# A change to a kernel

A Trainium2 kernel in raw Bass. Each change is traced through the code before it is run; then its result is given, and at the end why.

## The inputs

From the reference program:

~~~python
D_MODEL = 1024
BATCH = 1
SEQ = 256
DEPTH = 1
CHUNK = 64
N_MEM = 256
EPS = 1e-6
NEG_INF = -1e30
N_NORMS = 6
BRANCH_DIM = D_MODEL // 2
N_BRANCH = 3
HEAD_DIM = 64
A_Q_HEADS = BRANCH_DIM // HEAD_DIM
A_KV_HEADS = 2
A_GROUP = A_Q_HEADS // A_KV_HEADS
A_Q_DIM = A_Q_HEADS * HEAD_DIM
A_KV_DIM = A_KV_HEADS * HEAD_DIM
WINDOW = 128
WINDOW_CHUNKS = WINDOW // CHUNK
ATT_BLOCK = 128
SGU_CHUNK = 128
SGU_GROUPS = 4
SGU_DIM = BRANCH_DIM
SGU_GROUP_DIM = SGU_DIM // SGU_GROUPS
POOL_WINDOWS = (2, 4, 8, 16)
POOL_GROUPS = 4
POOL_DIM = BRANCH_DIM
POOL_GROUP_DIM = POOL_DIM // POOL_GROUPS
IN_SIZES = (A_Q_DIM, A_KV_DIM, A_KV_DIM, SGU_DIM, SGU_DIM, POOL_DIM, N_BRANCH * D_MODEL)
IN_DIM = A_Q_DIM + 2 * A_KV_DIM + 2 * SGU_DIM + POOL_DIM + N_BRANCH * D_MODEL
MEM_HEADS = 4
MEM_HEAD_DIM = 128
MEM_DIM = MEM_HEADS * MEM_HEAD_DIM
D_FF = 4 * D_MODEL
DEPTH_2 = 2
N_A = DEPTH_2 // 2
N_B = DEPTH_2 - N_A
N_HEADS = D_MODEL // HEAD_DIM
N_META = 16
BLOCK = 128
CONV_WIDTH = 3
def setup_inputs(seed=0):
    out = dict(first_inputs(seed))
    for name, value in second_inputs(seed + 1).items():
        if name != "x":
            out[name + "_2"] = value
    return out
def setup_inputs(seed=0):
    import zlib
    import numpy as np
    out = dict(_drawn_inputs(seed))
    spreads = {}
    factors = {'attn_sinks': 8.0,
     'norm_mix_g_2': 5.196,
     'norm_ffn_g_2': 4.959,
     'ffn_conv_b_2': 8.0,
     'rw_w1_2': 8.0,
     'rw_w2_2': 8.0,
     'rw_a0_2': 4.356,
     'rw_a1_2': 4.645,
     'rw_a2_2': 4.725,
     'rw_lnx_g_2': 64.0,
     'rw_lnx_b_2': 64.0,
     'kv_norm_g_2': 26.658,
     'final_norm_g_2': 8.082}
    for name, (base, spread) in spreads.items():
        noise = np.random.default_rng([zlib.crc32(name.encode()), seed]).standard_normal(out[name].shape)
        drawn = base * np.exp(spread * noise) if base else spread * noise
        out[name] = __import__('jax').numpy.asarray(drawn.astype(out[name].dtype))
    for name, factor in factors.items():
        out[name] = (out[name] * factor).astype(out[name].dtype)
    return out
~~~

## The kernel

This version passes the check below. Parts that the changes do not touch are left out, as marked.

~~~python
from contextlib import ExitStack
from dataclasses import dataclass
import numpy as np
import concourse.bass as bass
from concourse import mybir
ALU = mybir.AluOpType
ACT = mybir.ActivationFunctionType
F32 = mybir.dt.float32
AX_X = mybir.AxisListType.X
P = 128
D = 1024
KT = D // P
S = 256
META = 16
L = S + META
RING = 8
BLK = 8 * P
# ... lines 18 to 20 left out
GB = 4
N_QKV, N_SU, N_SV, N_PC, N_GATE = 6, 4, 4, 4, 24
# ... lines 23 to 26 left out
STREAM = [("in", N_IN), ("branch", 12), ("out", 8), ("mem_kv", 8), ("mem_q", 4), ("mem_o", 4),
# ... lines 28 to 32 left out
FIRST = {}
_n = 0
for _name, _count in STREAM:
    FIRST[_name] = _n
    _n += _count
N_BLOCKS = _n
COLS = {}
# ... lines 40 to 44 left out
    COLS[_name] = _n
    _n += _count
N_COLS = _n
# ... lines 48 to 83 left out
    at, n = {}, 0
    for k, v in parts.items():
        at[k] = (n, n + v.shape[1])
# ... lines 87 to 91 left out
        self.eng, self.sem, self.n, self.loop = eng, sem, 0, None
# ... lines 93 to 103 left out
        self.sem, self.names, self.next = sem, names.split(), 0
# ... lines 105 to 108 left out
    def wait(self, eng, name, it=None):
# ... lines 110 to 113 left out
        self.sem, self.at, n = sem, {}, 0
# ... lines 115 to 117 left out
    def wait(self, eng, name, n=1):
        eng.wait_ge(self.sem, self.at[name] + n)
@dataclass
class Seven:
    first: int
    t: int
    groups: list
    banks: tuple
    place: dict
    i0: int
    n: int
    off: int
    own: bool
    step: int = 1
    pair0: int = 0
    group0: int = 0
    sums0: int = 0
    def block(self, i, g=0):
        return self.first + 2 * (len(self.groups) * i + g)
    def pair(self, i):
        return self.pair0 + (i - self.i0) // self.step
    def group(self, i, g):
        return self.group0 + len(self.groups) * ((i - self.i0) // self.step) + g
    def pairs(self):
        return range(self.i0, self.n, self.step)
    def turn(self, i):
        return i // self.step % 2
    def taken(self, i):
        return self.off + 2 * (i - 2 * self.step + 1)
class Space:
    def __init__(self, tensor, width):
        self.t, self.width, self.at = tensor, width, 0
# ... lines 150 to 161 left out
def program(nc, stream, x_t, mem_t, meta_t, cols_d, consts_d, sinks_d, ws_t, b_sp, w_pool,
            w1_d, a1_d, g1_d, w2_d, a2_d, g2_d, out_t):
    with ExitStack() as ctx:
        def sem(name):
            return ctx.enter_context(nc.semaphore(name))
        ring = ctx.enter_context(nc.sbuf_tensor("ring", [P, RING, BLK], F32))
        consts = ctx.enter_context(nc.sbuf_tensor("consts", [P, CONSTS.shape[1]], F32))
        cols = ctx.enter_context(nc.sbuf_tensor("cols", [P, N_COLS], F32))
        res = ctx.enter_context(nc.sbuf_tensor("res", [P, KT, L], F32))
        small = ctx.enter_context(nc.sbuf_tensor("small", [P, 64], F32))
        rs = ctx.enter_context(nc.sbuf_tensor("rs", [P, L], F32))
# ... lines 173 to 175 left out
        ps = ctx.enter_context(nc.psum_tensor("ps", [P, 8, 512], F32))
# ... lines 177 to 194 left out
        qkv = one.take(N_QKV, S)
# ... lines 196 to 207 left out
        merged = one.take(KT, S)
        memn = one.take(KT, S)
        sq_at = one.at
        sq = one.take(KT, S)
# ... lines 212 to 231 left out
        assert sums_at + 4096 <= gates_at
        XSUM = {"down": [arena[:, a:a + 2048].rearrange("p (k t) -> p k t", k=FF // 2)
                         for a in (sums_at, sums_at + 2048, free_at)]}
# ... lines 235 to 241 stand in the diff
        init_done = sem("init_done")
        x_scaled, mem_added = sem("x_scaled"), sem("mem_squares_added")
        ld_cols, ld_rest = sem("ld_cols"), sem("ld_rest")
        ev = {}
        for name in ("qfirst", "qkvs", "gate", "branch", "out", "mem_k", "mem_v", "mem_q", "up", "down"):
            ev[name] = sem("ev_" + name)
        sqd, summed, rooted, normed = sem("squared"), sem("summed"), sem("rooted"), sem("normed")
# ... lines 249 to 269 left out
        T2 = L // 2
        K0 = META - 4
        L2 = L - K0
        def tokens(name):
            return slice(K0 if name in ("sb_q", "sb_o", "ffb_up", "ffb_down", "ffb") else 0, L)
        def compact(buf):
            n = buf.shape[1]
            return buf.rearrange("p n t -> p (n t)")[:, 0:n * L2].rearrange("p (n t) -> p n t", n=n)
        ORDER = (1, 6, 7, 4, 5, 2, 3)
        SPLIT = {1: (0, 0), 6: (0, 1), 7: (1, 0), 4: (1, 1), 5: (2, 0), 2: (2, 1), 3: (3, 0)}
        WIDE = {7: (0, 0), 5: (0, 1), 4: (1, 0), 3: (1, 1), 1: (2, 0), 6: (2, 1), 2: (2, 2)}
# ... lines 281 to 284 left out
        for name, y, sums in (("gate", Seven(FIRST["in"] + 18, P, [4], (0, 2), TIGHT, 0, GATES, 0, True), 1),
                              ("upq", Seven(FIRST["up"], P, [4], (3, 0), WIDE_UP, UH // 2, FF // 2, -UH, True), 1),
                              ("down", Seven(FIRST["down"], P, [4] * 4, (4, 0), SPLIT, 0, 4, 0, True), 4),
                              ("rw_o", Seven(FIRST["rw_o"], T2, [4], (0, 4), SPLIT, 1, 4, GB, True), 1),
# ... lines 289 to 296 stand in the diff
            y.pair0, y.group0, y.sums0 = n_pairs, n_groups, n_sums
            SEVEN[name] = y
# ... lines 299 to 301 left out
            bank, at = y.place[p]
            return ps[:, y.banks[y.turn(i)] + bank, at * y.t:(at + more) * y.t]
# ... lines 304 to 310 stand in the diff
            eng.wait_ge(landed[b % RING], v if it is None else it * 16 + v)
        two = Space(arena, width)
# ... lines 313 to 315 left out
        bb, k2 = bk[:, 0], bk[:, 1]
# ... lines 317 to 323 left out
        two.at = 4 * KT * L
        twa, twa_back, tg1_first, tg0 = two.take(L), two.take(L), two.take(L), s16b
        two.at = lora_at
# ... lines 327 to 334 left out
        two.at = lora_at
# ... lines 336 to 338 left out
        two.at = lora_at + KT * (64 + 64 + 160) + 4 * D + 4 * KT * L
        en = two.take(KT, L)
        dec = two.take(KT, NC)
        two.at = chunk_at
# ... lines 343 to 349 left out
        two.at = lw_at
# ... lines 351 to 354 left out
        hf = three.take(KT, L)
# ... lines 356 to 358 left out
        hq = three.take(KT, L)
        kT, vT, qT, oT = [three.take(KT, L) for _ in range(4)]
        uu = three.take(4, L)
        at = KT * L * 3 + 4 * L + F2 * L
# ... lines 363 to 370 left out
        at = KT * L * 7 + 4 * L + F2 * L
# ... lines 372 to 378 left out
        at = three.at
# ... lines 380 to 382 left out
        square_x = [[arena[:, at + (4 * b + n) * 4 * T2:at + (4 * b + n + 1) * 4 * T2].rearrange("p (k t) -> p k t", k=4)
                     for n in range(4)] for b in range(2)]
        at += 32 * T2
# ... lines 386 to 392 stand in the diff
        SRC["gate"] = SRC["upq"] = h.rearrange("p (k b) t -> p k b t", b=2)
        XSUM["upq"] = [arena[:, y1_at + 512 * n:y1_at + 512 * (n + 1)].rearrange("p (k t) -> p k t", k=4)
# ... lines 395 to 397 left out
        XSUM["gate"] = [merged.rearrange("p n t -> p (n t)")[:, 512 * n:512 * (n + 1)].rearrange(
# ... lines 399 to 406 left out
            return x[:, :, 0, 0:t], x[:, :, 0, t:2 * t], x[:, :, 1, 0:t], x[:, :, 1, t:2 * t]
        def x_summed_quarters(name):
# ... lines 409 to 420 stand in the diff
            ev[name] = sem("ev_" + name)
        ld_l = sem("ld_lora")
# ... lines 423 to 469 left out
        hq_scaled, final = sem("queries_scaled"), sem("final_slices")
        k_z, k_vt, k_vk, k_abs, k_exp, k_ln, k_zr, k_l1, k_l, k_sfx, k_arg, k_w, k_o, k_od = [
# ... lines 472 to 474 left out
        def second_sync(sp):
            for i in range(4):
                sp.wait_ge(final, i + 1)
                sp.dma_start(out_t[:, 2 * i:2 * i + 2, :], hf[:, 2 * i:2 * i + 2, META:L]).then_inc(stored, 16)
            sp.wait_ge(stored, 16 * 4)
        def second_tensor(pe, mm, tiles, total):
            def squares_at(i):
                if i < 3:
                    pe.wait_ge(sq_part, i + 1)
                else:
                    pe.wait_ge(sqd, 5)
# ... lines 486 to 553 left out
            def value_block(n, at, freed):
                tiles("rw_v", FIRST["rw_v"] + n, 1, xm[2], L, j0=n)
                if n == 0:
                    act2m.wait(pe, "tg1_moved")
                lora_out(16 + n, beside(at), freed, g2s, tg0[:, :], g2t, tg1[0:32, :])
# ... lines 559 to 592 left out
            def first_outputs(j, part, freed, g0, slices):
# ... lines 594 to 601 left out
                if freed:
                    last.then_inc(used, 1)
# ... lines 604 to 612 left out
            pe.sem_inc(ev["rw_o"], GB)
# ... lines 614 to 620 left out
            def ffn(name, i, before):
                up, down = name + "_up", name + "_down"
                pe.sem_inc(ev[up], GB)
                pe.wait_ge(ev[before], GB + 6)
                for m in range(F2):
# ... lines 626 to 630 left out
                    for s in (2 * m, 2 * m + 1):
# ... lines 632 to 643 left out
                        last.then_inc(used, 1)
# ... lines 645 to 647 left out
                seven_products(pe, mm, down, lambda: pe.wait_ge(ev[up], GB + 2 * F2))
            ffn("ffa", 0, "rw_o")
            pe.wait_ge(ev["ffa_up"], GB + 2 * F2)
            pe.sem_inc(ev["sb_k"], GB)
            pe.wait_ge(ev["ffa_down"], 6)
            tiles("sb_k", FIRST["sb_k"], 2, hf, L, bank0=4, norm=lambda k: pe.wait_ge(res_scaled, 8 + k + 1),
                  after=lambda: total_of(1, 7))
# ... lines 655 to 665 stand in the diff
            pe.wait_ge(k_od, KT)
            pe.sem_inc(ev["sb_o"], GB)
            tiles("sb_o", FIRST["sb_o"], 2, compact(oT), L2)
            seven_products(pe, mm, "sb_o")
            ffn("ffb", 2, "sb_o")
            total_of(3, 4)
        def seven_products(pe, mm, name, second=None, only=None, within=None):
            y = SEVEN[name]
            b11, b12, b21, b22 = x_quarters(name)
            t1, t2, t3, t4 = x_summed_quarters(name)
            x_of = {1: b11, 2: b21, 3: b22, 4: t4, 5: t1, 6: t2, 7: t3}
            lead, end = [{y.place[p][0]: p for p in order} for order in (ORDER[::-1], ORDER)]
            for i in y.pairs() if only is None else (only,):
                if y.taken(i) > 0:
                    pe.wait_ge(ev[name], y.taken(i))
                if second and i == y.i0 + 1:
                    second()
                for g, n in enumerate(y.groups):
                    b, done = y.block(i, g), 4 * y.group(i, g)
                    s1, s2, s3, s4 = [WSUM[name][y.group(i, g) % 2][:, x] for x in range(4)]
                    a11, a12, a21, a22 = w_quarters(b)
                    w_of = {1: a11, 2: a12, 3: s4, 4: a22, 5: s1, 6: s2, 7: s3}
                    arrived(pe, b)
                    arrived(pe, b + 1)
# ... lines 690 to 697 stand in the diff
                        bank = y.place[p][0]
                        for l in range(n):
                            last = mm(product_at(y, i, p), w_of[p][:, l, :], x_of[p][:, 4 * g + l, :],
                                      g == 0 and l == 0 and p == lead[bank],
                                      g == len(y.groups) - 1 and l == n - 1 and p == end[bank])
                        if g == len(y.groups) - 1 and p in (6, 4, 2):
                            last.then_inc(products, 1)
                    last.then_inc(used, 2)
# ... lines 706 to 711 left out
        def weight_sums(dve, tt, name, i, g):
# ... lines 713 to 718 left out
            if y.step == 1 and (b - 4 >= y.block(y.i0) or not y.own):
                dve.wait_ge(used, b - 2)
            elif i >= y.i0 + 2 * y.step:
                dve.wait_ge(used, y.block(i - 2 * y.step + 1))
# ... lines 723 to 728 left out
        def x_sums(link, tt, name, at=slice(None)):
            b11, b12, b21, b22 = [x[:, at, :] for x in x_quarters(name)]
            t1, t2, t3, t4 = [x[:, at, :] for x in x_summed_quarters(name)]
            link(tt(t1, b12, b11, ALU.subtract))
            link(tt(t2, b22, t1, ALU.subtract))
            tt(t3, b22, b12, ALU.subtract)
            tt(t4, b21, t2, ALU.subtract).then_inc(x_summed, 1)
        def seven_vector(dve, tt, name, quads, then=None, ready=1):
            y = SEVEN[name]
            work = [(name, i, g) for i in range(y.i0, y.n) for g in range(len(y.groups))]
            if then:
                work.append((then, SEVEN[then].i0, 0))
            for at, (_, i, g) in enumerate(work):
                if ready <= at + 1 < len(work):
                    weight_sums(dve, tt, *work[at + 1])
                if g == 0 and at and at < len(work) - bool(then):
                    quads(i - 1)
            quads(y.n - 1)
        def chunk_tensor(pe, mm):
# ... lines 748 to 751 left out
            def grams(c):
                for hq in range(2):
                    if c == 0 and hq == 0:
                        pe.wait_ge(scan_fed, 1)
                    if c:
                        pe.wait_ge(gram_masked, 4 * (c - 1) + 2 * hq + 2)
# ... lines 758 to 976 left out
            spread_a(2)
            spread_a(3)
# ... lines 979 to 996 stand in the diff
                last = nc.tensor.transpose(ps[0:KW[n], 7, n * P:(n + 1) * P], vT[:, u, n * P:n * P + KW[n]], ident)
            last.then_inc(k_vt, 1)
        def stick_tensor(pe, mm, t):
# ... lines 1000 to 1005 stand in the diff
                    pe.wait_ge(k_arg, u)
                for e in range(2):
                    for i in range(3):
                        last = mm(ps[:, 4 + e, ZC[i]:ZC[i] + L - Q0[i]], const("after")[0:KW[i], :],
                                  ll[b][0:KW[i], e, ZC[i]:ZC[i] + L - Q0[i]], True, i == 2)
                        for j in range(i + 1, 3):
                            w, at = L - Q0[j], ZC[i] + Q0[j] - Q0[i]
                            last = mm(ps[:, 4 + e, at:at + w],
                                      const("ones")[0:KW[j], :], ll[b][0:KW[j], e, ZC[j]:ZC[j] + w], False, j == 2)
                last.then_inc(k_sfx, 1)
# ... lines 1016 to 1028 stand in the diff
                        r = slice(64 * p, 64 * p + 64)
                        last = mm(ps[r, 6, Q0[i] - K0:L2], vk2[0:KW[i], b, i, r],
                                  ee[u % 3][0:KW[i], p, ZC[i]:ZC[i] + L - Q0[i]], i == 0, i == 2)
                last.then_inc(k_o, 1)
        def load_lora(act):
            for dst, src in ((wa_now[:, :, 0:64], w1_d), (wa_now[:, :, 64:P], a1_d), (g1s, g1_d), (w2s[0:64, :], w2_d), (a2s[64:P, :], a2_d),
                             (g2s, g2_d[0:P, :]), (g2t[0:32, :], g2_d[P:160, :])):
                act.dma_start(dst, src).then_inc(ld_l, 16)
        def second_scalar(act, link, f, root):
            cp = nc.scalar.copy
            for i in range(4):
                act.wait_ge(res_up, i + 1)
                f(xm[0][:, 2 * i:2 * i + 2, :], res[:, 2 * i:2 * i + 2, :], ACT.Square).then_inc(
# ... lines 1042 to 1063 left out
            def value_kept(n):
                act.wait_ge(used, FIRST["rw_v"] + n + 1)
# ... lines 1066 to 1078 left out
            act.wait_ge(used, FIRST["rw_k"] + 8)
# ... lines 1080 to 1092 left out
                lora_kept(16 + n, 4 + (17 + n) % GB)
            chunk_scalar(act)
            residual_scalar(act, f, "rw_o", ("ffn_g", 0), seven=1)
# ... lines 1096 to 1102 stand in the diff
                stick_scalar(act, f, t)
            residual_scalar(act, f, "sb_o", ("ffn_g", 8), seven=1)
            ffn_scalar(act, f, root, "ffb", 1, 12)
            residual_scalar(act, f, "ffb_down", ("fin_g", 0), seven=0)
            root(4, L2, which=13)
        def residual_scalar(act, f, name, gain, seven):
            for j in range(KT):
# ... lines 1110 to 1113 left out
                f(sqb[:, j, at], res[:, j, at], ACT.Square).then_inc(res_sq, 1)
                f(hf[:, j, at], res[:, j, at], ACT.Copy, scale=col(gain[0], gain[1] + j)).then_inc(res_scaled, 1)
        def ffn_scalar(act, f, root, name, layer, which):
# ... lines 1117 to 1121 left out
            for m in range(F2):
                if m % 2:
                    keep_first_product(act, name + "_up", m)
                for s in (2 * m, 2 * m + 1):
                    act.wait_ge(ev[name + "_up"], GB + s + 1)
                    act.wait_ge(ffm, m0 + m + 1)
                    f(cu[:, s % 4, :], uu[:, s % 4, :], ACT.Identity, scale=cols[:, wc + s:wc + s + 1],
                      bias=cols[:, bc + s:bc + s + 1]).then_inc(ffc, 1)
                act.wait_ge(conv_done, layer * 2 * F2 + 2 * m + 1)
                f(cu[:, (2 * m) % 4, :], cu[:, (2 * m) % 4, :], ACT.Silu).then_inc(ffs, 1)
        def chunk_scalar(act):
            f, cp = nc.scalar.activation, nc.scalar.copy
            def turn(c):
                if c < NC - 1:
# ... lines 1136 to 1138 left out
                    for p in range(2):
                        src = ps[:, 6 + p, :].rearrange("p (q j) -> p q j", q=KT)
# ... lines 1141 to 1167 left out
            def squared_a(i):
                y_pe.wait(act, "centred_a", i + 1)
                f(y_sq[:, 2 * i:2 * i + 2, PART_A], ps[:, BANK_A[i], 0:2 * TA].rearrange("p (n t) -> p n t", n=2),
                  ACT.Square).then_inc(y_act.sem, 1)
# ... lines 1172 to 1189 left out
            f(y_sq[:, :, PART_B], ps[:, 0, :].rearrange("p (n t) -> p n t", n=KT), ACT.Square).then_inc(y_act.sem, 1)
# ... lines 1191 to 1205 left out
        def second_vector(dve, link, v, tt, stt, ts, inverse_root, take):
            cpv = v.tensor_copy
# ... lines 1208 to 1315 left out
            def add_to_res(name, i):
                for j in range(2):
                    dve.wait_ge(used, FIRST[name] + j + 1)
                    at = tokens(name)
                    tt(res[:, j, at], res[:, j, at], gps(j % GB, L - at.start), ALU.add).then_inc(ev[name], 1)
            def quads_to_res(name, i, which, queries=False):
# ... lines 1322 to 1346 left out
                dve.wait_ge(used, y.block(i + 1))
# ... lines 1348 to 1352 left out
                if queries:
# ... lines 1354 to 1356 left out
                    if i == 3:
                        last.then_inc(hq_scaled, 1)
            def quads_scaled(name, i, dst):
                y = SEVEN[name]
                q = QUADS[name][y.turn(i)]
                p1, u2, uv = q[:, 0, 0:y.t], q[:, 1, 0:y.t], q[:, 2:4, 0:y.t]
                quarters = dst.rearrange("p a (b t) -> p (a b) t", b=2)
                two = lambda p: product_at(y, i, p, 2).rearrange("p (a t) -> p a t", a=2)
                dve.wait_ge(used, y.block(i + 1))
                dve.wait_ge(p1_kept, y.pair(i) + 1)
                link(tt(u2, p1, product_at(y, i, 6), ALU.add))
                tt(quarters[:, 2, :], p1, product_at(y, i, 2), ALU.add)
                link(tt(uv, two(7), over(u2, 2), ALU.add))
                tt(quarters[:, 0:4:3, :], uv, two(4), ALU.add)
                link(tt(quarters[:, 1, :], uv[:, 0, :], product_at(y, i, 5), ALU.add))
                at = tokens(name) if name == "sb_q" else slice(0, 2 * y.t)
                tt(dst, dst, over(rs[:, at], 2), ALU.mult).then_inc(ev[name], 2)
# ... lines 1374 to 1383 left out
            seven_vector(dve, tt, "ffa_down", lambda i: quads_to_res("ffa_down", i, 1, queries=True), ready=2)
            weight_sums(dve, tt, "sb_k", 1, 0)
            dve.wait_ge(res_scaled, 8 * 2)
            x_sums(link, tt, "sb_k")
            inverse_root(11, L)
# ... lines 1389 to 1398 stand in the diff
            dve.wait_ge(k_od, KT)
            x_sums(link, tt, "sb_o")
            weight_sums(dve, tt, "sb_o", 1, 0)
            add_to_res("sb_o", 2)
            seven_vector(dve, tt, "sb_o", lambda i: quads_to_res("sb_o", i, 2))
# ... lines 1404 to 1411 left out
            for i in range(4):
                part = hf[:, 2 * i:2 * i + 2, META:L]
                tt(part, part, over(rs[:, META - K0:L2], 2), ALU.mult).then_inc(final, 1)
        def ffn_vector(dve, link, tt, stt, name, layer, quads_scaled):
# ... lines 1416 to 1419 left out
            dve.sem_inc(ffm, 2)
            up, down = name + "_up", name + "_down"
            for m in range(F2):
# ... lines 1423 to 1426 left out
                else:
                    for s in (2 * m, 2 * m + 1):
                        dve.wait_ge(used, b + s + 1)
                        tt(uu[:, s % 4, :], gps(3 + 4 * (s % 2), width), rs[:, 0:width], ALU.mult).then_inc(ev[up], 1)
# ... lines 1431 to 1449 left out
        def chunk_vector(dve, link, v, tt, cpv, gate_a, variance, inverse):
# ... lines 1451 to 1453 left out
            def grams(c):
                for hq in range(2):
                    dve.wait_ge(gram_ready, 2 * c + hq + 1)
# ... lines 1457 to 1566 left out
            lower(4)
            variance("a", 7, PART_A, TA)
            inverse("a", PART_A)
# ... lines 1570 to 1576 stand in the diff
                for i in range(3):
                    q0 = Q0[i] - i * P
                    at = slice(ZC[i], ZC[i] + KW[i] - q0)
                    stt(out=zs[b][:, :, at], in0=z[:, :, at], scalar=0.125, in1=over(const("strict_neg")[:, q0:KW[i]], 2),
                        op0=ALU.mult, op1=ALU.add)
                for i in range(2):
                    at = slice(ZC[i] + KW[i] - (Q0[i] - i * P), ZC[i + 1])
                    last = ts(zs[b][:, :, at], z[:, :, at], 0.125, None, ALU.mult)
# ... lines 1585 to 1600 stand in the diff
                stt(out=ll[b], in0=ll[b], scalar=-1.0, in1=e, op0=ALU.mult, op1=ALU.subtract).then_inc(k_l, 1)
# ... lines 1602 to 1609 stand in the diff
                with sp.Fori(0, turns) as i:
                    for b in range(b0, b0 + RING):
                        sp.wait_ge(used, i * RING + (b - RING + 1))
                        sp.dma_start(ring[:, b % RING, :], stream[bass.ds(i * RING + b, 1)].rearrange(
                            "o p c -> p (o c)")).then_inc(landed[b % RING], 16)
                for b in range(b0 + turns * RING, b1):
                    sp.wait_ge(used, b - RING + 1)
                    sp.dma_start(ring[:, b % RING, :], stream[b]).then_inc(landed[b % RING], 16)
            def in_pairs(name):
                y = SEVEN[name]
                per = len(y.groups)
                for i in range(4):
                    for g in range(per):
                        for r in range(2):
                            b = y.block(i, g) + r
# ... lines 1625 to 1632 stand in the diff
            assert b0 == N_BLOCKS
            second_sync(sp)
        @block.tensor
        def _(pe):
            def mm(out, lhs, rhs, start=True, stop=True):
                return nc.tensor.matmul(out, lhs, rhs, start=start, stop=stop)
            def tiles(name, b0, n, rhs, t, j0=0, norm=None, bank0=0, after=None):
                e = ev[name]
                def body(s, it=None):
                    b, j = b0 + s, j0 + s
                    arrived(pe, b, it)
                    pe.wait_ge(e, j + 1 if it is None else it * RING + (j + 1))
# ... lines 1645 to 1651 left out
                    last.then_inc(used, 1)
# ... lines 1653 to 1667 left out
            def total(bank, src, n, t, which, matrix="mean", squares=None):
                for k in range(n):
                    if squares:
# ... lines 1671 to 1676 stand in the diff
            pe.wait_ge(sqd, 1)
            pe.wait_ge(ld_c, 16)
            total(0, sq, KT, S, "in")
# ... lines 1680 to 1704 left out
            pe.wait_ge(sqd, 3)
# ... lines 1706 to 1727 left out
            pe.wait_ge(ld_s, 16 * 5)
# ... lines 1729 to 1737 left out
            pe.wait_ge(init_done, 2)
# ... lines 1739 to 1754 left out
            pe.sem_inc(ev["branch"], GB)
            for at, u in enumerate(ARMS):
# ... lines 1757 to 1761 left out
                src = (ya, yb, yc)[u % 3]
# ... lines 1763 to 1766 left out
                if at % 6 == 2:
                    last.then_inc(used, 1)
# ... lines 1769 to 1836 left out
            def mem_out(hh, j0, j1):
                for j in range(j0, j1):
# ... lines 1839 to 1845 left out
                    if hh and j % 2:
                        last.then_inc(used, 1)
# ... lines 1848 to 1854 left out
            def up_half(j, hh):
# ... lines 1856 to 1863 left out
                if hh:
                    last.then_inc(used, 1)
# ... lines 1866 to 1879 left out
            def total_hf():
# ... lines 1881 to 1883 left out
                mm(ps[:, 7, 0:S], const("mean"), sq[:, 1, :], False, True).then_inc(tail_pe.sem, 1)
            pe.sem_inc(ev["up"], GB)
# ... lines 1886 to 1891 left out
            def total_yf(tiles_of):
                for k in tiles_of:
                    if k < 7:
                        pe.wait_ge(y1_sq, max(k + 1, 6))
                    else:
                        pe.wait_ge(sqd, 4)
                    last = mm(ps[:, 6, 0:S], const("mean"), sq[:, k, :], k == 0, k == KT - 1)
                return last
            for i in range(4):
                seven_products(pe, mm, "down", lambda: pe.wait_ge(ev["upq"], FF - UH), only=i,
# ... lines 1902 to 1907 left out
        def _(act):
            link = Chain(act, act_chain)
            f = nc.scalar.activation
# ... lines 1911 to 1920 stand in the diff
            act.dma_start(consts[:, 3 * P:], consts_d[:, 3 * P:]).then_inc(ld_rest, 16)
            act.dma_start(xr, x_t).then_inc(ld_rest, 16)
            for dst, src in ((sink_sb, sinks_d), (wst, ws_t), (wpl, w_pool), (bsp, b_sp.to_broadcast([P, 512])),
                             (res[:, :, 0:META], meta_t)):
                act.dma_start(dst, src).then_inc(ld_s, 16)
            b = FIRST["in"]
            for j in range(4, 18):
                if j == 10:
                    act.wait_ge(ld_m, 16)
                    f(y1, memn, ACT.Square).then_inc(sqd, 1)
                act.wait_ge(used, b + j + 1)
                src = ps[:, j % GB, 0:S]
                if j < 6:
                    f(qkv[:, j, :], src, ACT.Copy).then_inc(ev["qkvs"], 1)
                elif j < 14:
                    f((su if j < 10 else sv)[:, (j - 6) % 4, :], src, ACT.Gelu_apprx_tanh).then_inc(ev["qkvs"], 1)
                else:
                    f(pcp[:, j - 14, META:L], src, ACT.Copy).then_inc(ev["qkvs"], 1)
# ... lines 1939 to 1981 left out
            def squares_of_y(j0, j1):
                for j in range(j0, j1):
                    if j % 2 == 0:
                        keep_first_product(act, "down", j // 2)
                    act.wait_ge(ev["down"], j + 1)
                    f(sq[:, j, :], y1[:, j, :], ACT.Square).then_inc(y1_sq if j < 7 else sqd, 1)
# ... lines 1988 to 1991 left out
            def square(dst, src):
                f(dst, src, ACT.Square).then_inc(tail_act.sem, 1)
            for j in range(KT):
# ... lines 1995 to 1997 left out
                f(y1[:, j, :], y1[:, j, :], ACT.Copy, scale=col("g_norm", 8 + j)).then_inc(tail_act.sem, 1)
            b = FIRST["mem_kv"]
            def keep_keys(j):
                act.wait_ge(used, b + j + 1)
# ... lines 2002 to 2004 left out
            for i in range(4):
                tail_dve.wait(act, "res_out", i + 1)
                for k in (2 * i, 2 * i + 1):
                    f(h[:, k, :], xr[:, k, :], ACT.Copy, scale=col("g_norm", 16 + k)).then_inc(tail_act.sem, 1)
# ... lines 2009 to 2017 left out
            act.wait_ge(used, FIRST["mem_kv"] + 8)
# ... lines 2019 to 2032 left out
            def root_ym(hh):
                act.wait_ge(summed, 6 + hh)
                f(rs[:, HALVES[hh]], ps[:, 6 + hh, 0:P], ACT.Sqrt, bias=eps_c).then_inc(rooted, 1)
            def scaled_hf(hh):
                for k in range(KT):
                    tail_dve.wait(act, ("res_ym0", "res_ym1")[hh], k // 4 + 1)
                    f(h[:, k, HALVES[hh]], xr[:, k, HALVES[hh]], ACT.Copy,
                      scale=col("g_norm", 32 + k)).then_inc(tail_act.sem, 1)
# ... lines 2041 to 2054 left out
            for s in range(UH):
                act.wait_ge(used, b + s + 1)
# ... lines 2057 to 2066 left out
            act.wait_ge(sqd, 4)
# ... lines 2068 to 2071 left out
        def _(dve):
# ... lines 2073 to 2075 left out
            def inverse_root(which, t):
                dve.wait_ge(rooted, which)
                link(v.reciprocal(rs[:, 0:t], rs[:, 0:t]))
            def residual_yf():
                inverse_root(8, S)
                for i in range(4):
                    c = slice(2 * i, 2 * i + 2)
# ... lines 2083 to 2096 stand in the diff
                c = slice(2 * i, 2 * i + 2)
                tt(h[:, c, :], hu[:, c, :], over(rs[:, 0:S], 2), ALU.mult).then_inc(norm_part if i < 3 else normed, 1)
            for j in range(4):
                dve.wait_ge(used, FIRST["in"] + j + 1)
                tt(qkv[:, j, :], ps[:, 4 + j, 0:S], rs[:, 0:S], ALU.mult).then_inc(ev["qfirst"], 1)
# ... lines 2102 to 2105 left out
            def gate_quads(i):
# ... lines 2107 to 2110 left out
                dve.wait_ge(used, y.block(i + 1))
# ... lines 2112 to 2121 left out
            dve.wait_ge(ld_s, 16 * 5)
            v.memset(wst[64:P, :, 0:64], 0.0)
            link(v.memset(pcp[:, :, 0:META], 0.0))
            dve.wait_ge(ld_m, 16)
            dve.wait_ge(sqd, 2)
            link(tt(memn, memn, col_wide("g_mem", 0, KT, S), ALU.mult))
            inverse_root(2, S)
            tt(memn, memn, over(rs[:, 0:S], KT), ALU.mult).then_inc(normed0, 1)
            v.memset(win_a[:, :, 0:META], 0.0)
            v.memset(win_b[:, :, 0:META], 0.0).then_inc(init_done, 1)
            dve.wait_ge(ld_rest, 32)
            for r in range(2):
# ... lines 2134 to 2147 left out
                if r == 0:
# ... lines 2149 to 2151 left out
                    tt(tmp, sv, sv, ALU.mult).then_inc(sqd, 1)
# ... lines 2153 to 2168 left out
            tt(sv, sv, over(rs[:, 0:S], 4), ALU.mult).then_inc(arms_dve.sem, 1)
# ... lines 2170 to 2185 left out
            for at, u in enumerate(ARMS):
# ... lines 2187 to 2191 left out
                src, g = ps[:, at % GB, 0:S], gates[:, 8 * br + n, :]
# ... lines 2193 to 2334 left out
        def _(pool):
# ... lines 2336 to 2352 left out
            for k in range(4):
                src = (win_a, win_b)[k % 2]
# ... lines 2355 to 2396 left out
def kernel(**a):
# ... lines 2398 to 2409 left out
    both = lambda w: w.reshape(*w.shape[:-1], 2, F2, P).swapaxes(-3, -2).reshape(w.shape)
# ... lines 2411 to 2422 left out
    stream = np.concatenate([parts[name] for name, _ in STREAM])
    cw, cb = both(a["ffn_conv_w_2"]), both(a["ffn_conv_b_2"])
    cols = np.concatenate(columns(
# ... lines 2426 to 2430 left out
    ins = {
        "stream": stream, "x_t": feature_tiles(a["x"][0]), "mem_t": feature_tiles(a["mem"][0]),
        "meta_t": feature_tiles(a["meta_tokens_2"]), "cols": np.ascontiguousarray(cols),
        "consts": CONSTS, "sinks": np.tile(a["attn_sinks"], (P, 1)),
        "ws_t": np.ascontiguousarray(a["w_spatial"][0].transpose(2, 0, 1)),
        "b_sp": a["b_spatial"][0].reshape(1, 512),
# ... lines 2437 to 2448 left out
~~~

## The check

Each version is built for the chip and then run in the instruction-level simulator with its race detector on. The run must end, and the outputs must be finite and agree with the reference within bounds. A version can fail by a data race, a semaphore race, a deadlock, NaN or inf, wrong values, a read of memory that it has not written, or a refusal by the build. The simulator fills memory that was never written with NaN and refuses most reads of bytes that still belong to an earlier tile.

## Change 1, to the kernel above

~~~diff
--- before.py
+++ after.py
@@ -235,7 +235,8 @@
         WSUM = {"down": [arena[:, a:a + 2048].rearrange("p (n k m) -> p n k m", n=4, k=4)
                          for a in (free_at + 2048, keys_at)]}
         QUADS = {"down": [arena[:, 512 * i:512 * (i + 1)].rearrange("p (n t) -> p n t", n=4) for i in range(2)]}
-        ld_c, ld_x, ld_m, ld_s = sem("ld_consts"), sem("ld_x"), sem("ld_mem"), sem("ld_small")
+        ld_c, ld_m, ld_s = sem("ld_consts"), sem("ld_mem"), sem("ld_small")
+        ld_x, ld_gains = [sem(f"ld_x{i}") for i in range(4)], sem("ld_gains")
         landed = [sem(f"landed{i}") for i in range(RING)]
         used = sem("blocks_used")
         act_chain, dve_chain, pool_chain = sem("act_chain"), sem("dve_chain"), sem("pool_chain")
@@ -289,8 +290,7 @@
                               ("ffa_up", Seven(FIRST["ffa_up"], T2, [4], (0, 4), WIDE, 1, F2, GB, True, 2), 1),
                               ("ffa_down", Seven(FIRST["ffa_down"], T2, [4, 4, 3], (4, 0), SPLIT, 0, 4, 0, True), 6),
                               ("sb_k", Seven(FIRST["sb_k"], T2, [4], (4, 0), WIDE, 1, 4, GB, True), 1),
-                              ("sb_v", Seven(FIRST["sb_v"], T2, [4], (4, 0), WIDE, 0, 4, GB, False), 0),
-                              ("sb_q", Seven(FIRST["sb_q"], L2 // 2, [4], (4, 0), WIDE, 0, 4, GB, False), 1),
+                              ("sb_q", Seven(FIRST["sb_v"], L2 // 2, [4], (4, 0), WIDE, 0, 4, GB, False), 2),
                               ("sb_o", Seven(FIRST["sb_o"], L2 // 2, [4], (0, 4), SPLIT, 1, 4, GB, True), 1),
                               ("ffb_up", Seven(FIRST["ffb_up"], L2 // 2, [4], (0, 4), WIDE, 1, F2, GB, True, 2), 1),
                               ("ffb_down", Seven(FIRST["ffb_down"], L2 // 2, [4, 4, 3], (4, 0), SPLIT, 0, 4, 0, True), 6)):
@@ -304,7 +304,6 @@
         def w_quarters(b):
             lower, upper = [ring[:, x % RING, :].rearrange("p (k c m) -> p k c m", k=4, c=2) for x in (b, b + 1)]
             return upper[:, :, 0, :], upper[:, :, 1, :], lower[:, :, 0, :], lower[:, :, 1, :]
-        SHARED = {"sb_v": 0}
         products, w_summed, p1_kept, x_summed = sem("products"), sem("weights_summed"), sem("p1_kept"), sem("x_summed")
         def arrived(eng, b, it=None):
             v = 16 * (b // RING + 1)
@@ -386,7 +385,7 @@
         square_q = [arena[:, at + 4 * T2 * n:at + 4 * T2 * (n + 1)].rearrange("p (n t) -> p n t", n=4)
                     for n in range(2)]
         assert at + 8 * T2 <= width
-        for n, (name, x) in enumerate((("rw_o", bb), ("sb_k", hf), ("sb_v", hf), ("sb_q", hq[:, :, K0:L]), ("sb_o", compact(oT)),
+        for n, (name, x) in enumerate((("rw_o", bb), ("sb_k", hf), ("sb_q", hq[:, :, K0:L]), ("sb_o", compact(oT)),
                                        ("ffa_up", hf), ("ffb_up", hf[:, :, K0:L]))):
             SRC[name] = x.rearrange("p (k b) t -> p k b t", b=2)
             XSUM[name], WSUM[name], QUADS[name] = square_x[name == "sb_q"], square_w, square_q
@@ -409,12 +408,15 @@
             t = [x[:, :, 0:SEVEN[name].t] for x in XSUM[name]]
             return t if len(t) == 4 else (t[0], t[1], x_quarters(name)[1], t[2])
         four = Space(arena, width)
+        four.at = KT * L
         Q0 = [K0, P, 2 * P]
         ZW = sum(L - q for q in Q0)
         zs, ll, ee = [[four.take(2, ZW) for _ in range(n)] for n in (2, 2, 3)]
         vk2 = four.take(2, 3, P)
         assert four.at <= KT * L * 2 + 4 * L + F2 * L
         ZC = [0, L2, L2 + L - P]
+        def value_block(j):
+            return FIRST["sb_v"] + KT + j
         KW = [P, P, META]
         for name in ("upq", "rw_r", "rw_k", "rw_v", "lora", "exp_kk", "exp_rk", "rw_o", "ffa_up", "ffa_down",
                      "sb_k", "sb_v", "sb_q", "sb_o", "ffb_up", "ffb_down"):
@@ -655,11 +657,9 @@
             pe.wait_ge(ev["ffa_down"], 8)
             seven_products(pe, mm, "sb_k")
             pe.wait_ge(ev["sb_k"], GB + 6)
-            pe.sem_inc(ev["sb_v"], GB)
-            seven_products(pe, mm, "sb_v", lambda: pe.wait_ge(ev["sb_k"], GB + 8))
-            pe.wait_ge(ev["sb_v"], GB + 6)
             pe.sem_inc(ev["sb_q"], GB)
-            seven_products(pe, mm, "sb_q", lambda: pe.wait_ge(ev["sb_v"], GB + 8))
+            seven_products(pe, mm, "sb_q", lambda: pe.wait_ge(ev["sb_k"], GB + 8))
+            value_tile(pe, mm, 0)
             pe.wait_ge(ev["sb_q"], GB + 8)
             for t in range(KT + 2):
                 stick_tensor(pe, mm, t)
@@ -690,8 +690,8 @@
                     if within and g == 2:
                         within()
                     if i == y.i0:
-                        pe.wait_ge(x_summed, y.sums0 + {"down": g + 1, "ffa_down": 2 * g + 2, "ffb_down": 2 * g + 2
-                                                        }.get(name, SHARED.get(name, 1)))
+                        pe.wait_ge(x_summed, y.sums0 + {"down": g + 1, "ffa_down": 2 * g + 2, "ffb_down": 2 * g + 2,
+                                                        "sb_q": 2}.get(name, 1))
                     for p in ORDER:
                         if p in (6, 7, 3):
                             pe.wait_ge(w_summed, done + {6: 2, 7: 3, 3: 4}[p])
@@ -979,18 +979,25 @@
         def keep_busy(pe, mm, n):
             for _ in range(n):
                 mm(ps[:, 6, L:512], const("ones"), consts[:, 0:512 - L])
+        def value_tile(pe, mm, j):
+            b = value_block(j)
+            arrived(pe, b)
+            if j >= 2:
+                pe.wait_ge(ev["sb_v"], j - 1)
+            for k in range(KT):
+                last = mm(ps[:, 3 - j % 2, 0:L], ring[:, b % RING, k * P:(k + 1) * P], hf[:, k, :], k == 0, k == KT - 1)
+            last.then_inc(used, 1)
         def z_products(pe, mm, u):
-            b = u % 2
-            if u >= 2:
-                pe.wait_ge(k_zr, u - 1)
+            if u >= 1:
+                pe.wait_ge(k_zr, u)
             for i in range(3):
                 for p in range(2):
                     r = slice(64 * p, 64 * p + 64)
-                    last = mm(ps[0:KW[i], 2 * b + p, ZC[i]:ZC[i] + L - Q0[i]], kT[r, u, i * P:i * P + KW[i]],
+                    last = mm(ps[0:KW[i], p, ZC[i]:ZC[i] + L - Q0[i]], kT[r, u, i * P:i * P + KW[i]],
                               compact(qT)[r, u, Q0[i] - K0:L2])
             last.then_inc(k_z, 1)
-            if u == 1:
-                keep_busy(pe, mm, 10)
+        def turn_values(pe, u):
+            pe.wait_ge(ev["sb_v"], u + 1)
             if u >= 1:
                 pe.wait_ge(k_vk, u)
             for n in range(3):
@@ -1000,6 +1007,7 @@
             u, b = t - 1, (t - 1) % 2
             if t == 0:
                 z_products(pe, mm, 0)
+                value_tile(pe, mm, 1)
             if 0 <= u < KT:
                 pe.wait_ge(k_l, u + 1)
                 if u >= 1:
@@ -1016,13 +1024,14 @@
             if t + 1 < KT:
                 z_products(pe, mm, t + 1)
             if 0 <= u < KT:
+                turn_values(pe, u)
+                if t + 1 < KT:
+                    value_tile(pe, mm, t + 1)
+                else:
+                    keep_busy(pe, mm, 4)
                 pe.wait_ge(k_vk, u + 1)
-                if u == 0:
-                    keep_busy(pe, mm, 6)
                 if u >= 1:
                     pe.wait_ge(k_od, u)
-                if u >= KT - 2:
-                    keep_busy(pe, mm, 4)
                 pe.wait_ge(k_w, u + 1)
                 for i in range(3):
                     for p in range(2):
@@ -1096,7 +1105,7 @@
             ffn_scalar(act, f, root, "ffa", 0, 10)
             residual_scalar(act, f, "ffa_down", ("kv_g", 0), seven=0)
             root(7, L, which=11)
-            for name in ("sb_k", "sb_v", "sb_q"):
+            for name in ("sb_k", "sb_q"):
                 for i in range(SEVEN[name].i0, 4):
                     keep_first_product(act, name, i)
             for t in range(KT + 2):
@@ -1389,10 +1398,12 @@
             for j in range(2):
                 dve.wait_ge(used, FIRST["sb_k"] + j + 1)
                 tt(kT[:, j, :], gps(4 + j), rs[:, 0:L], ALU.mult).then_inc(ev["sb_k"], 1)
-            seven_vector(dve, tt, "sb_k", lambda i: quads_scaled("sb_k", i, kT[:, 2 * i:2 * i + 2, :]), then="sb_v")
-            dve.wait_ge(hq_scaled, 1)
-            x_sums(link, tt, "sb_q")
-            seven_vector(dve, tt, "sb_v", lambda i: quads_scaled("sb_v", i, vT[:, 2 * i:2 * i + 2, :]), then="sb_q")
+            def keys_and_sums(i):
+                quads_scaled("sb_k", i, kT[:, 2 * i:2 * i + 2, :])
+                if i < 3:
+                    dve.wait_ge(hq_scaled, 1)
+                    x_sums(link, tt, "sb_q", slice(2 * i - 2, 2 * i))
+            seven_vector(dve, tt, "sb_k", keys_and_sums, then="sb_q")
             seven_vector(dve, tt, "sb_q", lambda i: quads_scaled("sb_q", i, compact(qT)[:, 2 * i:2 * i + 2, :]))
             for t in range(KT + 2):
                 stick_vector(dve, t, tt, stt, ts, cpv)
@@ -1570,7 +1581,7 @@
         def stick_vector(dve, t, tt, stt, ts, cpv):
             b, c, e = t % 2, (t - 1) % 2, ee[t % 3]
             if t < KT:
-                z = ps[:, 2 * b:2 * b + 2, 0:ZW]
+                z = ps[:, 0:2, 0:ZW]
                 dve.wait_ge(k_z, t + 1)
                 if t >= 2:
                     dve.wait_ge(k_w, t - 1)
@@ -1585,16 +1596,19 @@
                 last.then_inc(k_zr, 1)
                 dve.wait_ge(k_zr, t + 1)
                 ts(ll[b], zs[b], 0.0, None, ALU.max).then_inc(k_l1, 1)
-                dve.wait_ge(k_vt, t + 1)
-                if t >= 2:
-                    dve.wait_ge(k_o, t - 1)
-                cpv(vk2[:, b], ps[:, 7, 0:3 * P].rearrange("p (a b) -> p a b", a=3)).then_inc(k_vk, 1)
             if t >= 2:
                 dve.wait_ge(k_o, t - 1)
                 cpv(compact(oT)[:, t - 2, :], ps[:, 6, 0:L2]).then_inc(k_od, 1)
+            if t < KT:
+                dve.wait_ge(used, value_block(t) + 1)
+                tt(vT[:, t, :], ps[:, 3 - t % 2, 0:L], rs[:, 0:L], ALU.mult).then_inc(ev["sb_v"], 1)
             if 1 <= t <= KT:
                 dve.wait_ge(k_sfx, t)
                 tt(zs[c], zs[c], ps[:, 4:6, 0:ZW], ALU.add).then_inc(k_arg, 1)
+                dve.wait_ge(k_vt, t)
+                if t >= 3:
+                    dve.wait_ge(k_o, t - 2)
+                cpv(vk2[:, c], ps[:, 7, 0:3 * P].rearrange("p (a b) -> p a b", a=3)).then_inc(k_vk, 1)
             if t < KT:
                 dve.wait_ge(k_ln, t + 1)
                 dve.wait_ge(k_l1, t + 1)
@@ -1602,8 +1616,12 @@
         block = ctx.enter_context(nc.Block())
         @block.sync
         def _(sp):
-            sp.dma_start(cols[:], cols_d).then_inc(ld_cols, 16)
-            for b in range(RING):
+            gains = COLS["g_norm"] + 8
+            sp.dma_start(cols[:, 0:gains], cols_d[:, 0:gains]).then_inc(ld_gains, 16)
+            sp.dma_start(ring[:, 0, :], stream[0]).then_inc(landed[0], 16)
+            sp.dma_start(merged[:, 6:8, :], x_t[:, 6:8, :]).then_inc(ld_x[3], 16)
+            sp.dma_start(cols[:, gains:], cols_d[:, gains:]).then_inc(ld_cols, 16)
+            for b in range(1, RING):
                 sp.dma_start(ring[:, b, :], stream[b]).then_inc(landed[b], 16)
             def in_order(b0, b1):
                 turns = (b1 - b0) // RING
@@ -1625,8 +1643,17 @@
                             sp.wait_ge(used, b - RING + 1)
                             sp.dma_start(ring[:, b % RING, :], stream[y.first + per * (2 * i + r) + g]
                                          ).then_inc(landed[b % RING], 16)
+            def queries_ahead_of_values():
+                order = [FIRST[name] + j for name in ("sb_q", "sb_v") for j in range(KT)]
+                for b, src in enumerate(order, FIRST["sb_v"]):
+                    sp.wait_ge(used, b - RING + 1)
+                    sp.dma_start(ring[:, b % RING, :], stream[src]).then_inc(landed[b % RING], 16)
             b0 = RING
             for name in ("down", "ffa_down", "ffb_down"):
+                if name == "ffb_down":
+                    in_order(b0, FIRST["sb_v"])
+                    queries_ahead_of_values()
+                    b0 = FIRST["sb_o"]
                 in_order(b0, FIRST[name])
                 in_pairs(name)
                 b0 = SEVEN[name].block(4)
@@ -1671,6 +1698,9 @@
                         slice_done(sq_part, sqd, squares, k)
                     last = mm(ps[:, bank, 0:t], const(matrix), src[:, k, :], k == 0, k == n - 1)
                 last.then_inc(summed, 1)
+            pe.wait_ge(init_done, 1)
+            for _ in range(5):
+                mm(ps[:, 0, 0:S], qkv[:, 5, 0:P], qkv[:, 5, :])
             pe.sem_inc(ev["qfirst"], GB)
             pe.sem_inc(ev["qkvs"], GB)
             tiles("qfirst", FIRST["in"], 1, hu, S, bank0=4, norm=lambda k: pe.wait_ge(x_scaled, k // 2 + 1))
@@ -1911,10 +1941,13 @@
             def root(bank, t, scale=1.0, which=0):
                 act.wait_ge(summed, which)
                 f(rs[:, 0:t], ps[:, bank, 0:t], ACT.Sqrt, bias=eps_c, scale=scale).then_inc(rooted, 1)
-            act.dma_start(merged, x_t).then_inc(ld_x, 16)
+            for i in range(3):
+                act.dma_start(merged[:, 2 * i:2 * i + 2, :], x_t[:, 2 * i:2 * i + 2, :]).then_inc(ld_x[i], 16)
             act.dma_start(consts[:, 0:3 * P], consts_d[:, 0:3 * P]).then_inc(ld_c, 16)
-            act.wait_ge(ld_x, 16)
-            f(sq, merged, ACT.Square).then_inc(sqd, 1)
+            for i in range(4):
+                act.wait_ge(ld_x[i], 16)
+                ins = f(sq[:, 2 * i:2 * i + 2, :], merged[:, 2 * i:2 * i + 2, :], ACT.Square)
+            ins.then_inc(sqd, 1)
             act.wait_ge(init_done, 1)
             root(0, S, which=1)
             act.dma_start(memn, mem_t).then_inc(ld_m, 16)
@@ -2083,14 +2116,16 @@
                     dve.wait_ge(yg_done, 1 + i // 3)
                     link(tt(y1[:, c, :], y1[:, c, :], over(rs[:, 0:S], 2), ALU.mult))
                     tt(xr[:, c, :], xr[:, c, :], y1[:, c, :], ALU.add).then_inc(res_up, 1)
+            v.memset(qkv[:, 5, :], 1.0)
             v.memset(small[:, 0:1], EPS)
             v.memset(small[:, 1:2], GN_EPS)
             v.memset(small[:, 2:3], 1.0).then_inc(init_done, 1)
-            dve.wait_ge(ld_x, 16)
-            dve.wait_ge(ld_cols, 16)
+            dve.wait_ge(ld_gains, 16)
             for i in range(4):
                 c = slice(2 * i, 2 * i + 2)
+                dve.wait_ge(ld_x[i], 16)
                 tt(hu[:, c, :], merged[:, c, :], col_wide("g_norm", 2 * i, 2, S), ALU.mult).then_inc(x_scaled, 1)
+            dve.wait_ge(ld_cols, 16)
             inverse_root(1, S)
             dve.wait_ge(x_scaled, 4)
             for i in range(4):
~~~

### Trace

1. The diff, hunk by hunk.
- `ld_x` becomes four semaphores; `ld_gains` is new.
- The `sb_v` Seven goes; `sb_q` starts at block `FIRST["sb_v"]` with sums 2.
- `SHARED` and the `sb_v` entry of `SRC` go.
- `four.at = KT * L` moves `zs`, `ll`, `ee`, `vk2`; `value_block(j)` is new.
- PE main line: `sb_k`, `sb_q`, `value_tile(0)`; the `x_summed` wait for `sb_q` is 2.
- `value_tile` writes bank `3 - j % 2`; `z_products` uses banks 0 and 1 only; `turn_values` takes the transposes into bank 7.
- `stick_tensor` and `stick_vector` are reordered (`ev["sb_v"]`, `k_vt`, `k_vk`, `used`).
- DVE: `x_sums` of `sb_q` in two slices.
- SP and ACT: split loads of `cols` and `x_t`; queries streamed ahead of values.
- PE: five warm-up matmuls into bank 0 from `qkv[:, 5]`, which DVE memsets.

2. Does `four` still fit, and clear of `hf`? L = 272, K0 = 12, L2 = 260, Q0 = [12, 128, 256], ZW = 260 + 144 + 16 = 420. Size: 7 × 2 × 420 + 2 × 3 × 128 = 5880 + 768 = 6648. Start 2176, end 8824. F2: the groups [4, 4, 3] give 11 slices in each half, so 22. The bound is 4352 + 1088 + 22 × 272 = 11424, and 8824 is below it. `hf` is the first printed take of `three`, 2176 elements, so the new offset steps over it, which `value_tile` needs since it reads `hf` during the stick phase. The start of `three` and the takes in lines 356 to 358 are left out.

3. Does `four` overwrite `hq` or other live data? The first write is `zs[0]` on DVE after `k_z >= 1`, which follows `pe.wait_ge(ev["sb_q"], GB + 8)`. All `sb_q` products, which read `hq`, are then complete.

4. Ring and `used`. Let F = `FIRST["sb_v"]`. Positions F..F+7 carry `sb_q` weights, F+8..F+15 carry `sb_v`. Seven `sb_q` blocks are `first + 2i` = F, F+2, F+4, F+6; each adds 2, so `used` = F+8. `value_tile` calls: j = 0 on the main line, j = 1 at t = 0, j = t+1 at t = 1..6, giving 2..7. Eight increments end at F+16 = `FIRST["sb_o"]`, where `in_order` resumes. DVE waits `value_block(t) + 1` = F+9+t, met by tile t alone. SP loads position F+8+j at `used >= F+j+1`; `used` moves in twos there, on the last matmul of both blocks. The totals agree. A value block is now read as eight `[P, P]` slices; how the host lays out `sb_v` is in left-out lines.

5. `x_summed` for `sb_q`. `keys_and_sums` runs for i = 1, 2, 3 (i0 = 1). i = 1 gives `slice(0, 2)`, i = 2 gives `slice(2, 4)`, i = 3 none. Two increments, all four k rows, sums = 2, PE waits `sums0 + 2`. PE reaches that wait after `ev["sb_k"] >= GB + 6`; the second slice follows `quads_scaled(2)` on DVE with only `hq_scaled` as a wait. No cycle forms.

6. Banks between `sb_k` and `sb_q`. Banks (4, 0): turn 0 starts at 4, turn 1 at 0, three banks each. `sb_k` i = 2 uses 4..6, released at GB+6; i = 3 uses 0..2, released at GB+8. `sb_q` i = 0 takes 4..6 after GB+6, i = 1 takes 0..2 after `second()` at GB+8. `taken(i)` = 4 + 2(i−1) gives 2, 4, 6, 8 against the opening GB = 4. These waits cover each reuse.

7. `value_tile(0)` writes bank 3 with no wait on `ev["sb_v"]` while DVE still reads `sb_q` banks 4..6 and 0..2. Bank 3 is outside WIDE. Its earlier readers belong to `ffa_down` (SPLIT at bank 0 covers 0..3), released by `ev["ffa_down"] >= 8`. `value_tile(1)` writes bank 2 after `ev["sb_q"] >= GB + 8`, the last read of bank 2 by DVE; that quad waited on `p1_kept`, so ACT is done too. `hf` was complete for `sb_k`. For j ≥ 2 the wait `ev["sb_v"] >= j - 1` is the DVE read of tile j−2, the same bank: j = 2 waits 1, j = 7 waits 6.

8. z banks. `z_products(u)` waits `k_zr >= u`, raised by the last DVE read of banks 0 and 1 for u−1. The row halves p = 0, 1 still go to different banks.

9. Deadlock by hand. PE t = 0: z0, value 1, z1 (needs `k_zr` 1, DVE t = 0). DVE t = 0: `k_zr` = 1, `vT[0]`, `ev["sb_v"]` = 1, `k_l` = 1. DVE t = 1: `k_z` 2, `used` F+10, both from PE t = 0; then `k_sfx` 1 and `k_vt` 1. PE t = 1: suffix, z2 (needs `k_zr` 2, raised before those waits), `turn_values(0)`, value 2, then `k_vk` 1, which DVE raises. DVE t = 2: `k_w` 1 needs `k_arg` 1, already raised; `k_o` 1 ends PE t = 1. Middle, DVE t = 4: `k_z` 5 and value 4 come from PE t = 3. Last: PE t = 7 turns u = 6, PE t = 8 turns u = 7; DVE t = 8 copies with `k_vt` 8, t = 9 gives `k_od` 8. Each wait has its producer earlier.

10. Bank 7 and `vk2`. The transposes for u wait `k_vk >= u` (copy u−1) and `ev["sb_v"] >= u + 1` (`vT[u]`). At DVE t the copy goes to `vk2[:, (t-1) % 2]`, last read by output t−3, covered by `k_o >= t - 2`. The `tt` into `vT` has one PSUM input, which the Trainium skill's page "PSUM — Partial Sum Buffer" allows. `rs` is rewritten only after `k_od` 8 and later stages.

11. `keep_busy(4)` now runs at t = 7 and 8 before `k_od >= u`, writing bank 6 columns 272..511. DVE at step t reads bank 6 columns 0..259 after `k_o >= t - 1`. A bank collision? PE t = 7 first waits in `turn_values(6)` for `ev["sb_v"] >= 7` (DVE t = 6), too early, but also the suffix wait `k_l >= 7` (DVE t = 6) and `k_vk >= 6` (DVE t = 6). z8 is not issued at t = 7.

12. Following that through. DVE t = 7 reads bank 6 after `k_o >= 6` (PE t = 6), raising `k_od` to 6. PE t = 7 before `keep_busy` waits: `k_l >= 7`, `k_arg >= 6`, `ev["sb_v"] >= 7`, `k_vk >= 6`, all from DVE t = 6. `t + 1 < KT` is false at t = 7, so `keep_busy` runs; `k_od >= 6` comes only two lines later. The old code placed it after `pe.wait_ge(k_od, u)`. Nothing orders these four writes of bank 6 against the DVE copy. At t = 8, `k_l >= 8`, `ev["sb_v"] >= 8` and `k_vk >= 7` come from DVE t = 7, while DVE t = 8 reads bank 6 for `k_od` 7: the same gap. The PSUM page states that two engines on one bank and quadrant collide even at disjoint columns. Both accesses span all 128 partitions. The start flag clears only bits, so values in a simulator would survive, but the conflict stands.

13. The opening. The warm-up waits `init_done >= 1`, raised by the last of four DVE memsets; `qkv[:, 5]` is written first in that queue. ACT rewrites `qkv[:, 5]` after `used >= b + 6`, from later matmuls, which complete in program order. Bank 0 is read by ACT only after `summed` 1. Each `ld_x[i]` has one DMA and is waited by ACT and DVE. `col_wide("g_norm", 0..7)` lies below `gains`; `ld_cols` is still waited on by DVE.

14. Weighing. Counts, ring order and waits close in steps 4 to 10 and 13. One fault remains: the moved `keep_busy` writes bank 6 at t = 7 and 8 with no order against the DVE copy out of bank 6. The bytes are disjoint, so it shows only as a bank conflict, which the check counts as a data race. The forecast is a data race on PSUM bank 6.

Verdict before the run: it fails with a data race (chance of passing: 30 in 100).

### Result

The version failed with a data race.

~~~text
PsumBankConflict: PSUM bank conflict (core 0): PE WRITE(ps) and the earlier DVE READ(ps) both use PSUM bank 6, partitions 0-31, and nothing orders them: the earlier instruction is DVE instruction #1397 and engine PE is only synchronized with DVE instructions through #1390.
Prior Instruction I-12469 : DVE TensorCopy wait:S[stick_o]>=6 out=[dt.float32@arena_set+21428:[[38376, 128], [1, 260]]] in=[dt.float32@ps_set+3072:[[4096, 128], [1, 260]]]  update:S[stick_od]++1
Current Instruction I-7235 :  PE Matmult out=[dt.float32@ps_set+3344:[[4096, 128], [1, 240]]] in=[dt.float32@consts_set:[[3544, 128], [1, 240]], dt.float32@consts_set+256:[[3544, 128], [1, 128]]] start_tensor_calc=True stop_tensor_calc=True tile_size=(128, 128) tile_position=(0, 0) 
~~~

## Trying a fix

Step 12 found this fault. The DVE copy waiting `S[stick_o]>=6` at `ps_set+3072` is its t = 7 read of bank 6. The PE write at `ps_set+3344`, 240 columns from column 272, is `keep_busy(pe, mm, 4)`. It needs `k_od >= u` first; t = 8 is alike.

~~~diff
--- before.py
+++ after.py
@@ -1029,4 +1029,5 @@
                     value_tile(pe, mm, t + 1)
                 else:
+                    pe.wait_ge(k_od, u)
                     keep_busy(pe, mm, 4)
                 pe.wait_ge(k_vk, u + 1)
~~~

The new wait puts both runs of `keep_busy` behind the copies that raise `k_od` to 6 and 7. The risk is a cycle. DVE at step t raises `k_od` before it waits for `used`, `k_sfx` or `k_vt`; what it needs by then, `k_z` and `k_o`, comes from PE step t-1 or earlier. So the wait closes. A second fault in the late opening of `sb_o`, or in left-out lines, stays possible. Chance of passing: 88 in 100.

The patched version passed the check.

The run confirms that the added `pe.wait_ge(k_od, u)` orders the fillers after the copies in both trips and closes no cycle; the patched version was not run on a chip. It cures the fault. The fillers can no longer overlap the wait for `k_od`. The original wait below is now redundant at t = 7 and 8. The cycle argument above left out `dve.wait_ge(k_w, t - 1)`, which DVE at t = 7 also passes before the copy; the instruction that raises `k_w` stands in left-out lines, and the run that ended settles that wait. No run tested the t = 8 trip alone.

## Why change 1 failed

The deciding rule comes from the Trainium skill's page "PSUM — Partial Sum Buffer": two engines on one bank and quadrant at the same time collide even at different addresses. Before the change, `pe.wait_ge(k_od, u)` stood ahead of `keep_busy(pe, mm, 4)` and protected these lines. By that page a chip is exposed as well: an overlap raises `PSUM_COLLISION` and the colliding reader mostly gets wrong data (not run on a chip).

The trace in hindsight. Step 12 decided it. One phrase there is false: "`k_od >= 6` comes only two lines later"; the wait is the third line after `keep_busy`. The gap at t = 8 was not reported, since the run stopped at t = 7; the patched version closes it with the same wait. Step 11 says that PE t = 7 "first waits in `turn_values(6)`"; the suffix waits on `k_l` and `k_arg` stand before it in the code, which does not change the finding. Step 2 inferred F2 = 22 from the printed groups and relied on a layout of `three` whose lines are left out, step 4 left the host layout of `sb_v` open, and step 7 assumed the left-out releases of `ffa_down`. The patched version adds only the one wait and passes, so those doubts are settled for the simulator.

To carry over. When a filler matmul into a spare column range of a PSUM bank is moved, list the waits it crosses and check that each read or write by another engine in the same bank and quadrant is still ordered before or after it; disjoint columns in one bank and quadrant give no protection.
